# Opening RMS norm and first value tiles reworked to run per token tile, with the gain applied before the transpose

A Trainium2 kernel in raw Bass, reviewed for correctness before it was run.

## The reference

~~~python
import jax
import jax.numpy as jnp
from jax import lax
import numpy as np
D_MODEL = 1024
BATCH = 1
SEQ = 1024
DEPTH = 1
LRU_WIDTH = D_MODEL
LRU_BLOCK_W = 256
LRU_BLOCKS = LRU_WIDTH // LRU_BLOCK_W
CONV_W = 4
LRU_C = 8.0
N_HEADS = 8
HEAD_DIM = D_MODEL // N_HEADS
ATTN_WIDTH = N_HEADS * HEAD_DIM
Q_BLOCK = 128
N_GROUPS = 4
EXPERTS_PER_GROUP = 8
N_EXPERTS = N_GROUPS * EXPERTS_PER_GROUP
TOP_K = 2
D_EXPERT = D_MODEL // 2
ROUTE_BLOCK = 128
EPS = 1e-6
IN_WIDTHS = (LRU_WIDTH, LRU_WIDTH, ATTN_WIDTH, ATTN_WIDTH, ATTN_WIDTH, N_HEADS, D_MODEL, D_MODEL)
IN_WIDTH = sum(IN_WIDTHS)
kernel_name = 'hybrid_rglru_fox_hmoe'
def rms_norm(x, g):
    x32 = x.astype(jnp.float32)
    y = x32 * lax.rsqrt(jnp.mean(x32 * x32, axis=-1, keepdims=True) + EPS)
    return (y * g.astype(jnp.float32)).astype(x.dtype)
def causal_depthwise_conv(x, w, b):
    y = lax.conv_general_dilated(
        x, w[:, None, :].astype(x.dtype), window_strides=(1,),
        padding=[(CONV_W - 1, 0)], dimension_numbers=('NWC', 'WIO', 'NWC'),
        feature_group_count=x.shape[-1])
    return y + b.astype(x.dtype)
def _linear_recurrence_combine(e1, e2):
    a1, b1 = e1
    a2, b2 = e2
    return a1 * a2, a2 * b1 + b2
def rg_lru(xc, w_a, b_a, w_x, b_x, lam):
    B, S, C = xc.shape
    xb = xc.reshape(B, S, LRU_BLOCKS, LRU_BLOCK_W)
    r = jax.nn.sigmoid(jnp.einsum('bsnc,ncd->bsnd', xb, w_a).reshape(B, S, C).astype(jnp.float32) + b_a.astype(jnp.float32))
    i = jax.nn.sigmoid(jnp.einsum('bsnc,ncd->bsnd', xb, w_x).reshape(B, S, C).astype(jnp.float32) + b_x.astype(jnp.float32))
    log_a = -LRU_C * r * jax.nn.softplus(-lam.astype(jnp.float32))
    a = jnp.exp(log_a)
    mult = jnp.sqrt(-jnp.expm1(2.0 * log_a))
    b = mult * i * xc.astype(jnp.float32)
    _, h = lax.associative_scan(_linear_recurrence_combine, (a, b), axis=1)
    return h.astype(xc.dtype)
def forgetting_attention(q, k, v, log_f):
    B, S, H, Dh = q.shape
    scale = Dh ** -0.5
    c = jnp.cumsum(log_f, axis=1).transpose(0, 2, 1)
    outs = []
    for qb in range(S // Q_BLOCK):
        lo = qb * Q_BLOCK
        hi = lo + Q_BLOCK
        s = jnp.einsum('bqhd,bkhd->bhqk', q[:, lo:hi], k[:, :hi], preferred_element_type=jnp.float32) * scale
        s = s + c[:, :, lo:hi, None] - c[:, :, None, :hi]
        causal = jnp.arange(hi)[None, :] <= (lo + jnp.arange(Q_BLOCK))[:, None]
        s = jnp.where(causal, s, -jnp.inf)
        p = jax.nn.softmax(s, axis=-1)
        outs.append(jnp.einsum('bhqk,bkhd->bqhd', p.astype(v.dtype), v[:, :hi]))
    return jnp.concatenate(outs, axis=1).reshape(B, S, H * Dh)
def parallel_mixer(u, w_in, conv_w, conv_b, w_rg_a, b_rg_a, w_rg_x, b_rg_x, lam, b_forget,
                   w_lru_out, w_attn_out, w_out):
    B, S, _ = u.shape
    z = u @ w_in
    split_points = np.cumsum(IN_WIDTHS)[:-1].tolist()
    xr, gr, q, k, v, fl, m_lru, m_attn = jnp.split(z, split_points, axis=-1)
    h = rg_lru(causal_depthwise_conv(xr, conv_w, conv_b), w_rg_a, b_rg_a, w_rg_x, b_rg_x, lam)
    y_lru = (h * jax.nn.gelu(gr)) @ w_lru_out
    log_f = jax.nn.log_sigmoid(fl.astype(jnp.float32) + b_forget.astype(jnp.float32))
    o = forgetting_attention(q.reshape(B, S, N_HEADS, HEAD_DIM), k.reshape(B, S, N_HEADS, HEAD_DIM),
                             v.reshape(B, S, N_HEADS, HEAD_DIM), log_f)
    y_attn = o @ w_attn_out
    merged = jax.nn.sigmoid(m_lru) * y_lru + jax.nn.sigmoid(m_attn) * y_attn
    return merged @ w_out
def hierarchical_moe(xn, w_rg, b_rg, w_re, b_re, w1, w3, w2):
    B, S, D = xn.shape
    T = B * S
    xt = xn.reshape(T, D)
    g_logits = (xt @ w_rg).astype(jnp.float32) + b_rg.astype(jnp.float32)
    g_prob = jax.nn.softmax(g_logits, axis=-1)
    _, g_sel = lax.top_k(g_logits, 1)
    p_group = jnp.take_along_axis(g_prob, g_sel, axis=1)
    e_logits = ((xt @ w_re).astype(jnp.float32) + b_re.astype(jnp.float32)).reshape(T, N_GROUPS, EXPERTS_PER_GROUP)
    e_in_group = jnp.take_along_axis(e_logits, g_sel[:, :, None], axis=1)[:, 0]
    top_v, top_i = lax.top_k(e_in_group, TOP_K)
    comb_w = p_group * jax.nn.softmax(top_v, axis=-1)
    expert = g_sel * EXPERTS_PER_GROUP + top_i
    N = T * TOP_K
    flat_e = expert.reshape(N)
    flat_w = comb_w.reshape(N)
    flat_t = jnp.arange(N) // TOP_K
    order = jnp.argsort(flat_e, stable=True)
    sorted_e = flat_e[order]
    counts = jnp.bincount(flat_e, length=N_EXPERTS)
    padded = ((counts + ROUTE_BLOCK - 1) // ROUTE_BLOCK) * ROUTE_BLOCK
    pad_end = jnp.cumsum(padded)
    pad_start = pad_end - padded
    seg_start = jnp.cumsum(counts) - counts
    dest = pad_start[sorted_e] + jnp.arange(N) - seg_start[sorted_e]
    n_blocks = (N + N_EXPERTS * (ROUTE_BLOCK - 1) + ROUTE_BLOCK - 1) // ROUTE_BLOCK
    P = n_blocks * ROUTE_BLOCK
    slot_tok = jnp.full((P,), T, dtype=jnp.int32).at[dest].set(flat_t[order].astype(jnp.int32))
    slot_w = jnp.zeros((P,), xn.dtype).at[dest].set(flat_w[order].astype(xn.dtype))
    blk_expert = jnp.minimum(jnp.searchsorted(pad_end, jnp.arange(n_blocks) * ROUTE_BLOCK, side='right'), N_EXPERTS - 1)
    x_pad = jnp.concatenate([xt, jnp.zeros((1, D), xt.dtype)], axis=0)
    def expert_block(args):
        tok, e = args
        xb = x_pad[tok]
        hb = jax.nn.silu(xb @ w1[e]) * (xb @ w3[e])
        return hb @ w2[e]
    y = lax.map(expert_block, (slot_tok.reshape(n_blocks, ROUTE_BLOCK), blk_expert)).reshape(P, D)
    out = jnp.zeros((T + 1, D), xn.dtype).at[slot_tok].add(y * slot_w[:, None])[:T]
    return out.reshape(B, S, D)
def setup_inputs(seed: int = 0) -> dict:
    key = jax.random.key(seed)
    ks = jax.random.split(key, 23)
    f32 = jnp.float32
    def nrm(k, shape, fan_in):
        return jax.random.normal(k, shape, f32) * (fan_in ** -0.5)
    u = jax.random.uniform(ks[9], (DEPTH, LRU_WIDTH), f32, minval=0.9, maxval=0.999)
    a0 = u ** (1.0 / LRU_C)
    return {
        'x': jax.random.normal(ks[0], (BATCH, SEQ, D_MODEL), f32),
        'g_mix': 1.0 + 0.05 * jax.random.normal(ks[1], (DEPTH, D_MODEL), f32),
        'w_in': nrm(ks[2], (DEPTH, D_MODEL, IN_WIDTH), D_MODEL),
        'conv_w': nrm(ks[3], (DEPTH, CONV_W, LRU_WIDTH), CONV_W),
        'conv_b': 0.02 * jax.random.normal(ks[4], (DEPTH, LRU_WIDTH), f32),
        'w_rg_a': nrm(ks[5], (DEPTH, LRU_BLOCKS, LRU_BLOCK_W, LRU_BLOCK_W), LRU_BLOCK_W),
        'b_rg_a': 0.02 * jax.random.normal(ks[6], (DEPTH, LRU_WIDTH), f32),
        'w_rg_x': nrm(ks[7], (DEPTH, LRU_BLOCKS, LRU_BLOCK_W, LRU_BLOCK_W), LRU_BLOCK_W),
        'b_rg_x': 0.02 * jax.random.normal(ks[8], (DEPTH, LRU_WIDTH), f32),
        'lru_lambda': jnp.log(a0) - jnp.log1p(-a0),
        'b_forget': 2.0 + 0.1 * jax.random.normal(ks[10], (DEPTH, N_HEADS), f32),
        'w_lru_out': nrm(ks[11], (DEPTH, LRU_WIDTH, D_MODEL), LRU_WIDTH),
        'w_attn_out': nrm(ks[12], (DEPTH, ATTN_WIDTH, D_MODEL), ATTN_WIDTH),
        'w_out': nrm(ks[13], (DEPTH, D_MODEL, D_MODEL), D_MODEL),
        'g_ffn': 1.0 + 0.05 * jax.random.normal(ks[14], (DEPTH, D_MODEL), f32),
        'w_route_group': nrm(ks[15], (DEPTH, D_MODEL, N_GROUPS), D_MODEL),
        'b_route_group': 0.01 * jax.random.normal(ks[16], (DEPTH, N_GROUPS), f32),
        'w_route_expert': nrm(ks[17], (DEPTH, D_MODEL, N_EXPERTS), D_MODEL),
        'b_route_expert': 0.01 * jax.random.normal(ks[18], (DEPTH, N_EXPERTS), f32),
        'w_exp_gate': nrm(ks[19], (DEPTH, N_EXPERTS, D_MODEL, D_EXPERT), D_MODEL),
        'w_exp_up': nrm(ks[20], (DEPTH, N_EXPERTS, D_MODEL, D_EXPERT), D_MODEL),
        'w_exp_down': nrm(ks[21], (DEPTH, N_EXPERTS, D_EXPERT, D_MODEL), D_EXPERT),
        'g_final': 1.0 + 0.05 * jax.random.normal(ks[22], (D_MODEL,), f32),
    }
def reference(x, g_mix, w_in, conv_w, conv_b, w_rg_a, b_rg_a, w_rg_x, b_rg_x, lru_lambda, b_forget,
              w_lru_out, w_attn_out, w_out, g_ffn, w_route_group, b_route_group, w_route_expert,
              b_route_expert, w_exp_gate, w_exp_up, w_exp_down, g_final):
    for l in range(DEPTH):
        u = rms_norm(x, g_mix[l])
        x = x + parallel_mixer(u, w_in[l], conv_w[l], conv_b[l], w_rg_a[l], b_rg_a[l], w_rg_x[l], b_rg_x[l],
                               lru_lambda[l], b_forget[l], w_lru_out[l], w_attn_out[l], w_out[l])
        v = rms_norm(x, g_ffn[l])
        x = x + hierarchical_moe(v, w_route_group[l], b_route_group[l], w_route_expert[l], b_route_expert[l],
                                 w_exp_gate[l], w_exp_up[l], w_exp_down[l])
    return rms_norm(x, g_final)
_drawn_inputs = setup_inputs
def setup_inputs(seed=0):
    import zlib
    import numpy as np
    out = dict(_drawn_inputs(seed))
    spreads = {}
    factors = {'b_rg_a': 24.215,
     'b_rg_x': 7.984,
     'b_forget': 120.216,
     'b_route_group': 5.589,
     'b_route_expert': 3.73}
    for name, (base, spread) in spreads.items():
        noise = np.random.default_rng([zlib.crc32(name.encode()), seed]).standard_normal(out[name].shape)
        drawn = base * np.exp(spread * noise) if base else spread * noise
        out[name] = jnp.asarray(drawn.astype(out[name].dtype))
    for name, factor in factors.items():
        out[name] = (out[name] * factor).astype(out[name].dtype)
    return out
~~~

## The kernel before

This version passed the check below.

Parts that the change does not touch are left out, as marked.

~~~python
from collections import namedtuple
import concourse.bass as bass
from concourse import mybir
F32 = mybir.dt.float32
F32R = mybir.dt.float32r
I32 = mybir.dt.int32
ALU = mybir.AluOpType
ACT = mybir.ActivationFunctionType
AX = mybir.AxisListType
P = 128
D = 1024
T = 1024
KD = D // P
NT = T // P
HALF = 512
NH = 8
HD = D // NH
WB = 256
CONV_W = 4
LRU_C = 8.0
EPS = 1e-6
NG = 4
EG = 8
NE = NG * EG
FE = 512
XR, GR, QC, KC, VC, FL, ML, MA = 0, D, 2 * D, 3 * D, 4 * D, 5 * D, 5 * D + NH, 6 * D + NH
NEG = -3.0e38
SCALE = (1.0, -HD ** -0.5)
HALVED = [(kind, i) for kinds in ("KQ", "G", "LA") for i in range(D // WB) for kind in kinds]
NBLOCKS, NQK = len(HALVED), 2 * (D // WB)
RING = 11
USED = ("A11", "S1", "S2", "A12", "S3", "S4", "A22")
MADE = ("A11", "S1", "S2", "A12", "A22", "S3", "S4")
SUMS = ("S1", "S2", "S4", "S3")
DIRECT = {"A11": 0, "A12": 1, "A22": 3}
BANKS, FIRST_BANK = 6, 4
O_ORDER = (2, 3, 0, 1, 6, 4, 5, 7)
VALUE_USE = (0, 0, 1 + D // WB // 2, 1 + D // WB // 2)
PW, PB, PBA, PBX, PS, PN, NPRM = 0, 4, 5, 6, 7, 8, 9
BLK = 96
MOST = -(-T // BLK)
MAXX = 2 * T // BLK + 2 * T // BLK % 2
RAW, SPLIT = 12, 3
RUN, DOWN_RUN = 2, 1
SLOTS = (NE + MAXX) * BLK
# ... lines 46 to 64 left out
class Kernel:
    def __init__(self, nc, ins, out):
# ... lines 67 to 69 left out
        dram = lambda name, shape, dt=F32: nc.dram_tensor(name, shape, dt).ap()
# ... lines 71 to 123 left out
        self.ps = [nc.alloc_psum_tensor(f"ps{t}", [P, 2 * HALF], F32) for t in range(4)]
    def sem(self, name):
        self.stage_sems.append(self.nc.alloc_semaphore(name))
# ... lines 127 to 132 left out
    def work(self):
        return Map(self.nc, self.work_start, self.high)
    def load_block(self, eng, s, p, src):
        if type(p) is not int or p > 0:
            eng.wait_ge(self.w_used[s], p)
        eng.dma_start(self.w_raw[s][:, :, :], src).then_inc(self.w_loaded[s], 16)
    def split_hi(self, act, s, p):
        act.wait_ge(self.w_loaded[s], 16 * (p + 1))
        act.wait_ge(self.w_used[s], p)
        act.activation(self.w_h[s][:, :, :], self.w_raw[s][:, :, :], ACT.Copy).then_inc(self.w_hi[s], 1)
    def split_lo(self, dve, s, p):
        dve.wait_ge(self.w_hi[s], p + 1)
        dve.tensor_tensor(self.w_l[s][:, :, :], self.w_raw[s][:, :, :], self.w_h[s][:, :, :].bitcast(F32),
                          ALU.subtract).then_inc(self.w_lo[s], 1)
    def w_block(self, w, col):
        return w.rearrange("(k p) n -> p k n", p=P)[:, :, bass.ds(col, WB)]
    def product(self, pe, ps, s, c, chunks_in=None, by_half=False, order=range(KD), first_in=None, only=range(KD)):
# ... lines 150 to 154 left out
                pe.wait_ge(chunks_in, n + 1)
            for w, u, first, last in ((wh, self.uh, n == 0, False), (wh, self.ul, False, False),
                                      (wl, self.uh, False, n == KD - 1)):
                for h in (half,) if by_half else range(2):
                    mm = pe.matmul(ps[:, h * HALF:(h + 1) * HALF], w[:, k, :], u[:, k, h * HALF:(h + 1) * HALF],
                                   start=first, stop=last)
        return mm
    def product_rows(self, pe, ps, s, tile, uh, ul, ks=range(KD)):
        rows = slice(tile * P, (tile + 1) * P)
        for k in ks:
            for u, w, first, last in ((uh, self.w_h, k == 0, False), (uh, self.w_l, False, False),
                                      (ul, self.w_h, False, k == KD - 1)):
                mm = pe.matmul(ps, u[:, k, rows], w[s][:, k, :], start=first, stop=last)
        return mm
    def norm_in(self):
        nc, k_ = self.nc, self
        self.halves_map()
        work = self.work()
        st = self.first_st
        square = work.put("na_square", [P, D])
        total = work.put("na_total", [P, NT])
        mean = work.put("na_mean", [P, NT])
        rstd = work.put("na_rstd", [P, NT])
        power = work.put("na_power", [P, NT])
        n_rows = (CONV_W + 6) * KD
        rows = work.put("na_rows", [n_rows, P])
        e, w1, dw, ln, eq = (work.put(f"na_{n}", [P, KD]) for n in ("e", "w1", "dw", "ln", "eq"))
        x_loaded = [self.sem(f"na_x{t}") for t in range(NT)]
        prm_loaded, prm_mm, prm_turned = self.sem("na_prm"), self.sem("na_prm_mm"), self.sem("na_prm_turned")
        consts = self.sem("na_consts")
        squared, averaged, powered, scaled = (self.sem(f"na_{n}") for n in ("squared", "averaged", "powered", "scaled"))
        turned, high, low = self.sem("na_turned"), self.sem("na_high"), self.sem("na_low")
        self.u_low = low
        sp_exp, sp_one, sp_ln, own = (self.sem(f"na_{n}") for n in ("sp_exp", "sp_one", "sp_ln", "own"))
        self.softplus_own = own
        xt = self.mix
        ins = self.ins
        vectors = [ins["conv_w"]] + [ins[n] for n in ("conv_b", "b_rg_a", "b_rg_x", "lru_lambda", "g_mix", "g_ffn")]
        turn = k_.ps[3][:, HALF:HALF + n_rows]
        chunk = lambda k: k_.ps[1 + k % 4 // 2][:, k % 2 * HALF:(k % 2 + 1) * HALF]
        turn_v = turn.rearrange("p (v k) -> p k v", k=KD)
        def sync(sp):
            for h in range(2):
                for t in range(4 * h, 4 * h + 4):
                    sp.dma_start(xt[:, t, :], k_.x[t * P:(t + 1) * P, :]).then_inc(x_loaded[t], 16)
                k_.load_block(sp, h, 0, k_.w_block(k_.w_in, VC + WB * h))
                if h == 0:
                    row = 0
                    for src in vectors:
                        if src is vectors[0]:
                            n, flat = CONV_W * KD, src.rearrange("a j (k p) -> (a j k) p", p=P)
                        else:
                            n, flat = KD, src.rearrange("a (k p) -> (a k) p", p=P)
                        sp.dma_start(rows[row:row + n, :], flat).then_inc(prm_loaded, 16)
                        row += n
        def scalar(act):
            def squares(ts):
                for t in ts:
                    act.wait_ge(x_loaded[t], 16)
                    act.activation(square[:, :], xt[:, t, :], ACT.Square,
                                   accum_out=total[:, t:t + 1]).then_inc(squared, 1)
                    act.wait_ge(squared, t + 1)
            def high_part(h, ks):
                for k in ks:
                    act.wait_ge(turned, h * KD + k + 1)
                    act.activation(k_.uh[:, k, h * HALF:(h + 1) * HALF], chunk(k), ACT.Copy,
                                   scale=k_.gm[:, k:k + 1]).then_inc(high, 1)
            squares(range(4))
            k_.split_hi(act, 0, 0)
            act.wait_ge(prm_turned, 2)
            high_part(0, range(KD))
            squares(range(4, NT))
            k_.value_high(act, 0, 0, st)
            high_part(1, range(4))
            k_.value_high(act, 0, 1, st)
            high_part(1, range(4, KD))
            k_.value_high(act, 0, 2, st)
            act.activation(e[:, :], k_.prm[:, :, PS], ACT.Exp, scale=-1.0).then_inc(sp_exp, 1)
            act.wait_ge(sp_one, 1)
            act.activation(ln[:, :], w1[:, :], ACT.Ln).then_inc(sp_ln, 1)
            k_.value_high(act, 0, 3, st)
        def gpsimd(pool):
            pool.memset(power[:, :], -0.5).then_inc(consts, 1)
            pool.memset(k_.ones[:, :], 1.0).then_inc(consts, 1)
            pool.wait_ge(consts, 2)
            pool.affine_select(out=k_.ident[:, :], in_=k_.ones[:, :], compare_op=ALU.is_equal, fill=0.0,
                               base=0, pattern=[[-1, P]], channel_multiplier=1).then_inc(consts, 1)
            pool.affine_select(out=k_.stri[:, :], in_=k_.ones[:, :], compare_op=ALU.is_gt, fill=0.0,
                               base=0, pattern=[[1, P]], channel_multiplier=-1).then_inc(consts, 1)
            for t in range(NT):
                pool.wait_ge(averaged, t + 1)
                pool.tensor_tensor(rstd[:, t:t + 1], mean[:, t:t + 1], power[:, t:t + 1], ALU.pow).then_inc(powered, 1)
        def tensor(pe):
            pe.wait_ge(consts, 4)
            pe.wait_ge(prm_loaded, 16 * len(vectors))
            pe.transpose(turn, rows[:, :], k_.ident[0:n_rows, 0:n_rows]).then_inc(prm_mm, 1)
            def turn_half(h, ks):
                pe.wait_ge(scaled, 4 * h + 4)
                for k in ks:
                    n = h * KD + k
                    if n >= 4:
                        pe.wait_ge(low, n - 3)
                    for t in range(4):
                        mm = pe.transpose(chunk(k)[:, t * P:(t + 1) * P],
                                          xt[:, 4 * h + t, k * P:(k + 1) * P], k_.ident[:, :])
                    mm.then_inc(turned, 1)
            turn_half(0, range(KD))
            pe.wait_ge(prm_turned, 3)
            pe.wait_ge(low, KD)
            for t in range(4):
                k_.value_tile(pe, 0, t)
                if t in (1, 2):
                    turn_half(1, range(4 * t - 4, 4 * t))
        def vector(dve):
            steps = Steps(dve, own)
            def scale(t):
                dve.wait_ge(powered, t + 1)
                dve.tensor_scalar(xt[:, t, :], xt[:, t, :], rstd[:, t:t + 1], None, ALU.mult).then_inc(scaled, 1)
            def scales(ts):
                for t in ts:
                    dve.wait_ge(squared, t + 1)
                    dve.tensor_scalar(mean[:, t:t + 1], total[:, t:t + 1], 1.0 / D, EPS, ALU.mult, ALU.add).then_inc(averaged, 1)
                    if t > ts[0]:
                        scale(t - 1)
                scale(ts[-1])
            def low_part(h, ks):
                for k in ks:
                    dve.wait_ge(high, h * KD + k + 1)
                    dve.scalar_tensor_tensor(out=k_.ul[:, k, h * HALF:(h + 1) * HALF],
                                             in0=chunk(k), scalar=k_.gm[:, k:k + 1],
                                             in1=k_.uh[:, k, h * HALF:(h + 1) * HALF].bitcast(F32),
                                             op0=ALU.mult, op1=ALU.subtract).then_inc(low, 1)
            scales(range(4))
            dve.wait_ge(prm_mm, 1)
            dve.tensor_copy(k_.prm[:, :, 0:PN], turn_v[:, :, 0:PN]).then_inc(prm_turned, 1)
            dve.tensor_copy(k_.gm[:, :], turn[:, PN * KD:(PN + 1) * KD]).then_inc(prm_turned, 1)
            dve.tensor_copy(k_.gf[:, :], turn[:, (PN + 1) * KD:(PN + 2) * KD]).then_inc(prm_turned, 1)
            k_.split_lo(dve, 0, 0)
            low_part(0, range(KD))
            scales(range(4, NT))
            k_.value_low(dve, 0, 0, st)
            low_part(1, range(4))
            k_.value_low(dve, 0, 1, st)
            low_part(1, range(4, KD))
            k_.value_low(dve, 0, 2, st)
            dve.wait_ge(sp_exp, 1)
            dve.tensor_scalar(w1[:, :], e[:, :], 1.0, None, ALU.add).then_inc(sp_one, 1)
            dve.wait_ge(sp_one, 1)
            steps.did(dve.tensor_scalar(dw[:, :], w1[:, :], -1.0, None, ALU.add))
            steps.did(dve.tensor_scalar(eq[:, :], dw[:, :], 0.0, None, ALU.is_equal))
            steps.did(dve.tensor_tensor(dw[:, :], dw[:, :], eq[:, :], ALU.add))
            steps.did(dve.reciprocal(dw[:, :], dw[:, :]))
            dve.wait_ge(sp_ln, 1)
            steps.did(dve.tensor_tensor(eq[:, :], eq[:, :], ln[:, :], ALU.add))
            steps.did(dve.tensor_tensor(eq[:, :], eq[:, :], dw[:, :], ALU.mult))
            steps.did(dve.tensor_tensor(eq[:, :], eq[:, :], e[:, :], ALU.mult))
            dve.tensor_scalar(k_.prm[:, :, PS], eq[:, :], LRU_C / 2, None, ALU.mult).then_inc(own, 1)
            dve.tensor_scalar(k_.prm[:, :, PN], eq[:, :], -LRU_C, None, ALU.mult).then_inc(own, 1)
            k_.value_low(dve, 0, 3, st)
        return Programs(sync, gpsimd, tensor, scalar, vector)
    def halves_map(self):
        turned = Map(self.nc, self.work_start - 4 * KD * T, self.high)
        self.t_h, self.t_l = ([turned.put(f"wn_t{n}{part}", [P, KD // 2, HALF], F32R) for n in range(1, 5)] for part in "hl")
        self.halves_at = turned.at
        same = Map(self.nc, self.work_start - 4 * KD * T, self.high)
        self.t_spare, self.t_full = ([same.put(f"wn_t{n}{part}", [P, KD // 2, HALF]) for n in range(1, 5)] for part in ("spare", "full"))
# ... lines 321 to 342 left out
    def part_high(self, act, n, name):
# ... lines 344 to 348 left out
        else:
            act.wait_ge(self.summed, 4 * n + SUMS.index(name) + 1)
        act.activation(self.a_h[self.piece_at(n, name) % RING][:, :, :], self.piece_source(n, name), ACT.Copy).then_inc(self.a_hi, 1)
    def part_low(self, dve, n, name):
        if n == NBLOCKS:
# ... lines 354 to 370 left out
    def value_ps(self, t):
        return (self.ps[3], self.ps[0])[t % 4 // 2][:, t % 2 * HALF:t % 2 * HALF + WB]
    def value_tile(self, pe, i, t):
        s, p = i % 2, VALUE_USE[i]
        n = NT * i + t
# ... lines 376 to 380 left out
        mm.then_inc(self.w_first[s] if t == 0 else self.w_used[s] if t == NT - 1 else self.v_mm, 1)
    def value_high(self, act, i, t, st):
        s, p = i % 2, VALUE_USE[i]
        n = NT * i + t
# ... lines 385 to 388 left out
        if n >= 4:
            act.wait_ge(self.v_stored[n // 2 % 2], 64 * (n // 4))
        act.activation(st[0][:, t % 4, :], self.value_ps(t), ACT.Copy).then_inc(self.v_hi, 1)
    def value_low(self, dve, i, t, st):
        n = NT * i + t
        dve.wait_ge(self.v_hi, n + 1)
# ... lines 395 to 413 left out
    def first_values(self):
# ... lines 415 to 428 left out
                "loaded", "hi", "lo", "mm", "sized", "turned", "abs", "exp", "one", "ln", "own", "zero", "log", "sum_mm",
                "sum_out", "sum_turned"))
        t_made, t_hi = self.sem("wn_t_made"), self.t_hi
        f_ps = k_.ps[2][0:NH, :]
        rows_ps, sum_ps, bias_ps = k_.ps[1][:, 0:NT * NH], k_.ps[1][:, HALF:HALF + NH * NT], k_.ps[1][0:NH * NT, P:2 * P]
        flat = lambda v: v[:, :, :].rearrange("p h t -> p (h t)")
        w_c = (k_.w_first, k_.w_used)
        T1, T2, T3, T4 = range(4)
        def sync(sp):
            sp.dma_start(f_raw[:, :, :], k_.w_in.rearrange("(k p) n -> p k n", p=P)[:, :, FL:FL + NH])\
                .then_inc(f_loaded, 16)
            sp.dma_start(b_f[:, :], k_.ins["b_forget"].rearrange("a h -> h a")).then_inc(f_loaded, 16)
            for t in range(0, NT, 2):
                k_.value_store(sp, 0, t, st)
            sp.wait_ge(k_.w_used[0], p0 + 1)
            k_.load_quarters(sp, 0)
            for t in range(0, NT - 2, 2):
                k_.value_store(sp, 1, t, st)
        def gpsimd(pool):
            pool.memset(before[:, :, 0], 0.0).then_inc(zero_set, 1)
        def tensor(pe):
            pe.wait_ge(k_.u_low, 2 * KD)
            for t in range(4, NT):
                k_.value_tile(pe, 0, t)
            pe.wait_ge(f_lo, 1)
            for k in range(KD):
                for w, u, first, last in ((f_h, k_.uh, k == 0, False), (f_h, k_.ul, False, False),
                                          (f_l, k_.uh, False, k == KD - 1)):
                    for h in range(2):
                        mm = pe.matmul(f_ps[:, h * HALF:(h + 1) * HALF], w[:, k, :],
                                       u[:, k, h * HALF:(h + 1) * HALF], start=first, stop=last)
            mm.then_inc(f_mm, 1)
            for t in range(3):
                k_.value_tile(pe, 1, t)
            pe.wait_ge(sized, 1)
            for t in range(NT):
                mm = pe.transpose(rows_ps[:, t * NH:(t + 1) * NH], f[:, t * P:(t + 1) * P], k_.ident[0:NH, 0:NH])
            mm.then_inc(f_turned, 1)
            for t in range(3, NT - 1):
                k_.value_tile(pe, 1, t)
            pe.wait_ge(log_out, NT)
            pe.matmul(sum_ps, k_.stri[:, :], flat(fr), start=True, stop=False)
            pe.matmul(sum_ps, k_.ones[:, :], flat(before), start=False, stop=True).then_inc(sum_mm, 1)
            k_.value_tile(pe, 1, NT - 1)
            pe.wait_ge(sum_out, 1)
            pe.transpose(bias_ps, flat(c_sum), k_.ident[:, :]).then_inc(sum_turned, 1)
        def scalar(act):
            def turned_high(n, made):
                act.wait_ge(t_made, made)
                act.activation(k_.t_h[n][:, :, :], k_.t_full[n][:, :, :], ACT.Copy).then_inc(t_hi, 1)
            act.wait_ge(f_loaded, 32)
            act.activation(f_h[:, :, :], f_raw[:, :, :], ACT.Copy).then_inc(f_hi, 1)
            k_.split_hi(act, 1, p0)
            for t in range(4, NT):
# ... lines 483 to 489 left out
            turned_high(T4, 8)
            act.wait_ge(abs_out, 1)
            act.activation(e[:, :, :], e[:, :, :], ACT.Exp, scale=-1.0).then_inc(d_exp, 1)
            act.wait_ge(one, 1)
            act.activation(eq[:, :, :], w1[:, :, :], ACT.Ln).then_inc(d_ln, 1)
            for t in range(3, NT):
                k_.value_high(act, 1, t, st)
                if t in (5, 6):
                    k_.part_high(act, 0, MADE[t - 5])
            act.wait_ge(sum_turned, 1)
            act.activation(bias[:, :], bias_ps, ACT.Copy).then_inc(bias_out, 1)
        def vector(dve):
            steps, made = Steps(dve, own), Steps(dve, t_made)
            def combine(out, a, b, op):
                made.did(dve.tensor_tensor(out, a, b, op))
            def turned_low(n, order):
                dve.wait_ge(t_hi, order)
                dve.tensor_tensor(k_.t_l[n][:, :, :], full(n), k_.t_h[n][:, :, :].bitcast(F32), ALU.subtract)
            full = lambda n: k_.t_full[n][:, :, :]
            spare = lambda n: k_.t_spare[n][:, :, :]
            u = lambda part, kk, th: k_.quarter(part, kk, th).bitcast(F32)
            dve.wait_ge(k_.u_low, 2 * KD)
            dve.wait_ge(k_.softplus_own, 9)
            dve.wait_ge(f_hi, 1)
            dve.tensor_tensor(f_l[:, :, :], f_raw[:, :, :], f_h[:, :, :].bitcast(F32), ALU.subtract).then_inc(f_lo, 1)
            combine(spare(T3), u(k_.uh, 0, 1), u(k_.ul, 0, 1), ALU.add)
            k_.split_lo(dve, 1, p0)
            k_.value_low(dve, 0, 4, st)
            combine(spare(T4), u(k_.uh, 1, 1), u(k_.ul, 1, 1), ALU.add)
            k_.value_low(dve, 0, 5, st)
            combine(full(T1), spare(T3), u(k_.uh, 0, 0), ALU.subtract)
            k_.value_low(dve, 0, 6, st)
            combine(full(T1), full(T1), u(k_.ul, 0, 0), ALU.subtract)
            k_.value_low(dve, 0, 7, st)
            combine(full(T2), spare(T4), full(T1), ALU.subtract)
            combine(full(T3), spare(T4), spare(T3), ALU.subtract)
            turned_low(T1, 1)
            combine(full(T4), u(k_.uh, 1, 0), full(T2), ALU.subtract)
            combine(full(T4), full(T4), u(k_.ul, 1, 0), ALU.add)
            dve.wait_ge(f_mm, 1)
            dve.tensor_scalar(f[:, :], f_ps, b_f[:, :], None, ALU.add).then_inc(sized, 1)
            k_.value_low(dve, 1, 0, st)
            turned_low(T3, 2)
# ... lines 533 to 563 left out
            dve.wait_ge(sum_mm, 1)
            dve.tensor_tensor(flat(c_sum), sum_ps, flat(fr), ALU.add).then_inc(sum_out, 1)
            k_.value_low(dve, 1, 6, st)
            k_.part_low(dve, 0, MADE[1])
            k_.value_low(dve, 1, 7, st)
        return Programs(sync, gpsimd, tensor, scalar, vector)
    def halves(self):
# ... lines 571 to 585 left out
        FINAL, JOINED = (C11, C22, C12, C21), (2, 6, 7, 5)
        READ = {"S2": 1, "A12": 2, "S3": 3, "S1": 5, "S4": 6, "A22": 7}
# ... lines 588 to 591 left out
        def sync(sp):
            def store(n, q):
# ... lines 594 to 600 left out
                else:
                    sp.wait_ge(final, 4 * n + FINAL.index(q) + 1)
                    rows = k_.gelu_d if kind == "G" else k_.sig_d["LA".index(kind)]
                    sp.dma_start(rows[2 * i + c][:, cols], quad(st_l, q).bitcast(F32)).then_inc(stored[q], 16)
            def load(n):
                sp.wait_ge(a_lo, 7 * n - 7 + MADE.index("A22") + 1)
# ... lines 607 to 652 left out
        def scalar(act):
            def copy(n):
                product_done(act, n, "A11")
                if n > 0:
                    act.wait_ge(stored[C11], 16 * k_.quads_until(n))
                act.activation(quad(st_l, C11).bitcast(F32), bank(n, "A11"), ACT.Copy).then_inc(copied, 1)
            def finish(n, q):
                act.wait_ge(added, 7 * n + JOINED[q])
                result = quad(st_l, q).bitcast(F32)
                if n < NQK:
                    if n > 0:
                        act.wait_ge(stored[q], 16 * k_.quads_until(n))
                    act.activation(quad(st_h, q), result, ACT.Copy, scale=scale_of(n)).then_inc(final, 1)
                else:
                    act.activation(result, result, ACT.Gelu_apprx_tanh if HALVED[n][0] == "G" else ACT.Sigmoid).then_inc(final, 1)
# ... lines 668 to 734 left out
    def lru_value(self):
# ... lines 736 to 855 left out
        def scalar(act):
            def xr_copy(i, c):
                act.wait_ge(w_c[c][i % 2], pair_of(i) + 1)
                if i > 0:
                    act.wait_ge(conv, 2 * (i - 1) + c + 1)
                act.activation(xr[:, c, pad:pad + T], in_ps[c][:, :], ACT.Copy).then_inc(xr_out[c], 1)
            def gates_high(i):
                act.wait_ge(rg_loaded, 32 * (i + 1))
                if i > 0:
                    act.wait_ge(gate_mm[1], 2 * i)
                act.activation(rg_h[:, :, :, :], rg_raw[:, :, :, :], ACT.Copy).then_inc(rg_hi, 1)
            def conv_high(i, c):
                act.wait_ge(conv, 2 * i + c + 1)
                if i > 0:
                    act.wait_ge(gate_mm[1], 2 * i)
                act.activation(xc_h[:, c, :], xc[:, c, :], ACT.Copy).then_inc(xch_done, 1)
            def values(i, *tiles):
                for t in tiles:
# ... lines 874 to 883 left out
            for i in range(turns):
# ... lines 885 to 887 left out
                for m in range(2):
# ... lines 889 to 894 left out
                    act.wait_ge(gate_mm[0], 2 * i + m + 1)
                    act.activation(a_of(i, m), gate_ps[0][:, :], ACT.Sigmoid, bias=prm(i, m, PBA)).then_inc(gate_out[0], 1)
                    act.wait_ge(gate_mm[1], 2 * i + m + 1)
                    act.activation(i_of(i, m), gate_ps[1][:, :], ACT.Sigmoid, bias=prm(i, m, PBX)).then_inc(gate_out[1], 1)
                for m in range(2):
                    act.wait_ge(gate_out[0], 2 * i + m + 1)
                    act.activation(k_.mix[:, 2 * i + m, :], a_of(i, m), ACT.Tanh, scale=prm(i, m, PS)).then_inc(t_done, 1)
                if i < turns - 1:
                    gates_high(i + 1)
                    conv_high(i + 1, 0)
                values(2, *{turns - 2: (0,), turns - 1: (4,)}.get(i, ()))
                for m in range(2):
                    act.wait_ge(t_done, 2 * i + m + 1)
                    act.activation(a_of(i, m), a_of(i, m), ACT.Exp, scale=prm(i, m, PN)).then_inc(a_done, 1)
                if i < turns - 1:
                    conv_high(i + 1, 1)
                values(2, *{turns - 2: (1,), turns - 1: (5,)}.get(i, ()))
                both = k_.mix[:, 2 * i:2 * i + 2, :]
                act.activation(both, both, ACT.Sqrt).then_inc(root, 1)
                values(2, *{turns - 2: (2, 3), turns - 1: (6, 7)}.get(i, ()))
                if i < turns - 1:
# ... lines 916 to 920 left out
            for k in range(KD):
                act.wait_ge(mixed, k + 1)
                act.activation(k_.uh[:, k, 0:HALF], k_.mix[:, k, 0:HALF], ACT.Copy).then_inc(k_.mix_hi, 1)
                if k in (1, 3, 6):
                    k_.value_high(act, 3, {1: 5, 3: 6, 6: 7}[k], vst)
        def vector(dve):
# ... lines 927 to 946 left out
            def recur(i, m):
                a, b, rt = a_of(i, m), i_of(i, m), k_.mix[:, 2 * i + m, :]
                dve.wait_ge(a_done, 2 * i + m + 1)
                dve.wait_ge(root, i + 1)
                steps.did(dve.scalar_tensor_tensor(out=rt, in0=a, scalar=1.0, in1=rt, op0=ALU.add, op1=ALU.mult))
                steps.did(dve.tensor_tensor(b, b, rt, ALU.mult))
# ... lines 953 to 997 left out
    def branch_out(self, branch):
# ... lines 999 to 1088 left out
        def scalar(act):
            if branch == 0:
                act.wait_ge(k_.w_used[1], p0)
            for n in range(KD):
                if branch == 1:
                    k_.o_high(act, n)
                else:
                    act.activation(k_.uh[:, n, new], k_.mix[:, n, new], ACT.Copy).then_inc(in_hi, 1)
            def mixed_high(i, s, c):
                if branch == 1 and (i, s, c) != (n_pairs - 1, 1, 1):
                    n = 4 * i + 2 * s + c
                    act.wait_ge(gated[s][c], i + 1)
                    act.activation(k_.mix_h[:, n, :], k_.mix[:, n, :], ACT.Copy).then_inc(mix_hi, 1)
            for i in range(n_pairs):
                k_.split_hi(act, 1, p0 + i)
# ... lines 1104 to 1153 left out
    def load_head_bias(self, eng, i, c):
        eng.dma_start(self.at_bias[c][:, :], self.bias_d[2 * i + c].partition_broadcast(P)).then_inc(self.bias_in[c], 16)
    def load_head_v(self, eng, i, c):
        for part in range(2):
# ... lines 1158 to 1169 left out
    def o_high(self, act, n):
        k = O_ORDER[n]
        act.wait_ge(self.o_in[k % 4], 16 * (k // 4 + 1))
        act.wait_ge(self.pv_mm, 2 * NH - (n < 2))
        act.activation(self.uh[:, k, :], self.o_stage[k][:, :], ACT.Copy).then_inc(self.o_hi, 1)
    def o_low(self, dve, n):
        k = O_ORDER[n]
# ... lines 1177 to 1179 left out
    def attention(self):
# ... lines 1181 to 1190 left out
        AHEAD = 4
# ... lines 1192 to 1203 left out
        TURNED = 3
# ... lines 1205 to 1207 left out
        VALUES = 8
# ... lines 1209 to 1227 left out
        def sync(sp):
# ... lines 1229 to 1234 left out
            def inverses(i, c, g):
                sp.wait_ge(inverted, tiles * i + NT * c + 8 - 4 * g)
                rows = k_.inv_d[4 * i + 2 * c + g]
                sp.dma_start(rows, inv[c][:, 4 * g:4 * g + 4]).then_inc(inv_stored[g], 16)
                sp.wait_ge(inv_stored[g], 16 * (2 * i + c + 1))
                later(sp, o_out, 4 * i + 2 * c - g)
                sp.dma_start(inv_b[g][:, :], rows.rearrange("p b -> (p b)").partition_broadcast(P)).then_inc(inv_in[g], 16)
            def head(i, c, first=False, last=False):
                inverses(i, c, 1)
# ... lines 1244 to 1286 left out
        def tensor(pe):
            def scores(i, n):
# ... lines 1289 to 1299 left out
                mm.then_inc(s_mm, 1)
            def turn(i, n):
                pe.wait_ge(exped, tiles * i + n + 1)
                if type(i) is int and (i, n) == (0, 0):
# ... lines 1304 to 1336 left out
        def scalar(act):
            def high(i, n):
                for st in of_tile[n]:
                    act.wait_ge(t_mm, len(parts) * i + st + 1)
                    later(act, pv_mm, 4 * i + n // 4 - 1)
                    act.activation(piece(pt_h, st), turned(st).rearrange("p (k q) -> p k q", q=P),
                                   ACT.Copy).then_inc(hi, 1)
            def exponent(i, n):
                keys = (block_of(n) + 1) * P
                act.wait_ge(least, tiles * i + n + 1)
                act.activation(sb[n % NT][:, 0:keys], sb[n % NT][:, 0:keys], ACT.Exp, scale=-1.0,
                               bias=small[:, n % 2, 0:1], accum_out=small[:, n % 2, 1:2]).then_inc(exped, 1)
            def step(i, n):
                if n < tiles:
# ... lines 1351 to 1365 left out
        def vector(dve):
            def low(i, n):
                for st in of_tile[n]:
                    dve.wait_ge(hi, len(parts) * i + st + 1)
# ... lines 1370 to 1379 left out
            def step(i, n):
# ... lines 1381 to 1386 left out
                if before:
                    _, m = before
                    at = block_of(m)
                    dve.reciprocal(inv[m // NT][:, at:at + 1], small[:, m % 2, 1:2]).then_inc(inverted, 1)
                if n < tiles:
                    c, keys = n // NT, (block_of(n) + 1) * P
                    dve.tensor_tensor_reduce(out=sb[n % NT][:, 0:keys], in0=k_.ps[n % 2][:, 0:keys],
                                             in1=bias[c][:, 0:keys], scale=1.0, scalar=-NEG, op0=ALU.add,
                                             op1=ALU.min, accum_out=small[:, n % 2, 0:1]).then_inc(least, 1)
                if (tile := back(i, n, VALUES)) and tile[1] % 4 == 3:
                    output(tile[0], tile[1] // 4)
# ... lines 1398 to 1410 left out
    def project_first(self):
        nc, k_, ins = self.nc, self, self.ins
        p0, self.pairs = self.pairs, self.pairs + 1
        PIECE = 16 * HALF
# ... lines 1415 to 1440 left out
        NL, NX = NG + NE, MAXX
# ... lines 1442 to 1473 left out
        def sync(sp):
# ... lines 1475 to 1477 left out
            rows = lambda w: w[0].rearrange("(k p) n -> p k n", p=P)
            sp.dma_start(b_r[:, 0:NG], ins["b_route_group"][0].partition_broadcast(P)).then_inc(const_in, 16)
            sp.dma_start(b_r[:, NG:NL], ins["b_route_expert"][0].partition_broadcast(P)).then_inc(const_in, 16)
            sp.dma_start(w_r[:, :, 0:NG], rows(ins["w_route_group"])).then_inc(const_in, 16)
            sp.dma_start(w_r[:, :, NG:NL], rows(ins["w_route_expert"])).then_inc(const_in, 16)
            for s in range(2):
                sp.dma_start(q_raw[:, s, :, :], k_.w_block(weights, WB * (2 + s))).then_inc(q_in[s], 16)
            sp.wait_ge(zeroed, 1)
            sp.dma_start(k_.slots_d.rearrange("(p n) a -> p (n a)", p=BLK), zeros[:, :]).then_inc(filled, 16)
            sp.wait_ge(filled, 16)
        def gpsimd(pool):
            pool.wait_ge(k_.w_used[1], p0)
            pool.memset(power[:, :], -0.5).then_inc(consts, 1)
            pool.memset(zeros[:, :], 0).then_inc(zeroed, 1)
            iota = lambda out, pattern, base, step: pool.iota(
                out, pattern, base=base, channel_multiplier=step,
                allow_small_or_imprecise_dtypes=True).then_inc(consts, 1)
            iota(i_grp[:, :, :], [[0, 2], [1, NG]], 100, 0)
            iota(i_grp0[:, :, :], [[0, 2], [1, NG]], 0, 0)
# ... lines 1497 to 1501 left out
            iota(slot_no[:, :], [[1, BLK]], 0, 0)
            pool.memset(before_t[:, 0, :], 0.0).then_inc(consts, 1)
        def tensor(pe):
            def first_columns(s, t, ks):
                mm = k_.product_rows(pe, k_.ps[t % 4][:, 0:WB], s, t, k_.mix_h, k_.mix_l, ks)
                if ks[-1] == KD - 1:
# ... lines 1508 to 1524 left out
        def scalar(act):
            act.wait_ge(k_.ao_gated[1][1], k_.n_pairs)
            act.activation(k_.mix_h[:, KD - 1, :], k_.mix[:, KD - 1, :], ACT.Copy).then_inc(in_hi, 1)
            k_.split_hi(act, 1, p0)
            for s in range(2):
                act.wait_ge(q_in[s], 16)
                act.activation(q_h[:, s, :, :], q_raw[:, s, :, :], ACT.Copy).then_inc(q_hi[s], 1)
        def vector(dve):
            dve.wait_ge(in_hi, 1)
# ... lines 1534 to 1556 left out
            dve.wait_ge(weighted, 1)
            dve.wait_ge(consts, 10)
            for s in range(2):
                dve.wait_ge(q_lo[s], 1)
        def rest():
# ... lines 1562 to 1569 left out
            def sync(sp):
                sp.dma_start(g_b[:, :], ins["g_ffn"][0].partition_broadcast(P)).then_inc(g_in, 16)
                sp.wait_ge(rows_mm, NT)
                for m in range(4):
                    k_.load_piece(sp, (0, 0, m), ("gate", "up")[m // 2], m % 2, 0, True)
            def gpsimd(pool):
# ... lines 1576 to 1578 left out
                for t in range(NT):
                    pool.wait_ge(averaged, t + 1)
                    pool.tensor_tensor(rstd[:, t:t + 1], mean[:, t:t + 1], power[:, t:t + 1], ALU.pow).then_inc(powered, 1)
                pool.wait_ge(rows_mm, NT)
                iota(limit[:, :, :], [[0, NE], [BLK, MOST - 1]], BLK, 0, late_consts)
# ... lines 1584 to 1591 left out
            def tensor(pe):
                def rows_product(t, ks):
                    if ks[0] == 0 and t >= 2:
                        pe.wait_ge(rows_added, t - 1)
# ... lines 1596 to 1825 left out
    def experts(self):
# ... lines 1827 to 1848 left out
        EARLY, LATER, SURPLUS = range(3)
# ... lines 1850 to 1857 left out
        ROOT = D ** -0.5
# ... lines 1859 to 2109 left out
        def vector(dve):
# ... lines 2111 to 2139 left out
            LAST = BLK * (NE - 1)
# ... lines 2141 to 2264 left out
NAMES = ("x", "g_mix", "w_in", "conv_w", "conv_b", "w_rg_a", "b_rg_a", "w_rg_x", "b_rg_x", "lru_lambda", "b_forget",
         "w_lru_out", "w_attn_out", "w_out", "g_ffn", "w_route_group", "b_route_group", "w_route_expert",
         "b_route_expert", "w_exp_gate", "w_exp_up", "w_exp_down", "g_final")
def kernel(**inputs):
# ... lines 2269 to 2273 left out
    ins = {name: nc.dram_tensor(name, a.shape, mybir.dt.from_np(a.dtype), kind="ExternalInput").ap()
           for name, a in arrays.items()}
    out = nc.dram_tensor("out", (T, D), F32, kind="ExternalOutput").ap()
# ... lines 2277 to 2280 left out
~~~

## The change

The opening norm is pipelined by tiles of 128 tokens instead of two halves of 512, so that transposes, splits and the first value products can start after the first one or two tiles of `x`. The inverse root moves from GpSimd's `pow` to a ScalarE `Sqrt` followed by a VectorE `reciprocal`, with an early dummy `Sqrt` to bring in the table. The gain `g_mix` is broadcast over partitions and multiplied into the rows with `rstd`, so the high and low parts become a plain copy and a subtraction over a whole [P, 8, 128] tile. The parameter transpose moves to the end of the stage, and the two later waits on `u_low` change from `2 * KD` to `NT`.

~~~diff
--- before.py
+++ after.py
@@ -172,132 +172,129 @@
         work = self.work()
         st = self.first_st
         square = work.put("na_square", [P, D])
         total = work.put("na_total", [P, NT])
-        mean = work.put("na_mean", [P, NT])
         rstd = work.put("na_rstd", [P, NT])
-        power = work.put("na_power", [P, NT])
+        eps, warm = work.put("na_eps", [P, 1]), work.put("na_warm", [P, 1])
         n_rows = (CONV_W + 6) * KD
         rows = work.put("na_rows", [n_rows, P])
         e, w1, dw, ln, eq = (work.put(f"na_{n}", [P, KD]) for n in ("e", "w1", "dw", "ln", "eq"))
+        g_b = work.put("na_g", [P, D])
         x_loaded = [self.sem(f"na_x{t}") for t in range(NT)]
-        prm_loaded, prm_mm, prm_turned = self.sem("na_prm"), self.sem("na_prm_mm"), self.sem("na_prm_turned")
+        g_loaded, prm_loaded, prm_mm, prm_turned = (self.sem("na_" + n) for n in ("g_in", "prm", "prm_mm", "prm_turned"))
         consts = self.sem("na_consts")
-        squared, averaged, powered, scaled = (self.sem(f"na_{n}") for n in ("squared", "averaged", "powered", "scaled"))
+        squared, rooted, inverted, scaled = (self.sem(f"na_{n}") for n in ("squared", "rooted", "inverted", "scaled"))
         turned, high, low = self.sem("na_turned"), self.sem("na_high"), self.sem("na_low")
         self.u_low = low
         sp_exp, sp_one, sp_ln, own = (self.sem(f"na_{n}") for n in ("sp_exp", "sp_one", "sp_ln", "own"))
         self.softplus_own = own
         xt = self.mix
         ins = self.ins
         vectors = [ins["conv_w"]] + [ins[n] for n in ("conv_b", "b_rg_a", "b_rg_x", "lru_lambda", "g_mix", "g_ffn")]
-        turn = k_.ps[3][:, HALF:HALF + n_rows]
-        chunk = lambda k: k_.ps[1 + k % 4 // 2][:, k % 2 * HALF:(k % 2 + 1) * HALF]
+        chunks = lambda t: k_.ps[1 + t % 2][:, :]
+        by_chunk = lambda ps: ps.rearrange("p (k n) -> p k n", n=P)
+        tokens = lambda u, t: u[:, :, t * P:(t + 1) * P]
+        turn = chunks(NT)[:, 0:n_rows]
         turn_v = turn.rearrange("p (v k) -> p k v", k=KD)
         def sync(sp):
-            for h in range(2):
-                for t in range(4 * h, 4 * h + 4):
-                    sp.dma_start(xt[:, t, :], k_.x[t * P:(t + 1) * P, :]).then_inc(x_loaded[t], 16)
-                k_.load_block(sp, h, 0, k_.w_block(k_.w_in, VC + WB * h))
-                if h == 0:
-                    row = 0
-                    for src in vectors:
-                        if src is vectors[0]:
-                            n, flat = CONV_W * KD, src.rearrange("a j (k p) -> (a j k) p", p=P)
-                        else:
-                            n, flat = KD, src.rearrange("a (k p) -> (a k) p", p=P)
-                        sp.dma_start(rows[row:row + n, :], flat).then_inc(prm_loaded, 16)
-                        row += n
+            def rows_in(t):
+                sp.dma_start(xt[:, t, :], k_.x[t * P:(t + 1) * P, :]).then_inc(x_loaded[t], 16)
+            rows_in(0)
+            sp.dma_start(g_b[:, :], ins["g_mix"][0].partition_broadcast(P)).then_inc(g_loaded, 16)
+            rows_in(1)
+            k_.load_block(sp, 0, 0, k_.w_block(k_.w_in, VC))
+            for t in range(2, NT):
+                rows_in(t)
+            row = 0
+            for src in vectors:
+                if src is vectors[0]:
+                    n, flat = CONV_W * KD, src.rearrange("a j (k p) -> (a j k) p", p=P)
+                else:
+                    n, flat = KD, src.rearrange("a (k p) -> (a k) p", p=P)
+                sp.dma_start(rows[row:row + n, :], flat).then_inc(prm_loaded, 16)
+                row += n
+            k_.load_block(sp, 1, 0, k_.w_block(k_.w_in, VC + WB))
         def scalar(act):
-            def squares(ts):
-                for t in ts:
-                    act.wait_ge(x_loaded[t], 16)
-                    act.activation(square[:, :], xt[:, t, :], ACT.Square,
-                                   accum_out=total[:, t:t + 1]).then_inc(squared, 1)
-                    act.wait_ge(squared, t + 1)
-            def high_part(h, ks):
-                for k in ks:
-                    act.wait_ge(turned, h * KD + k + 1)
-                    act.activation(k_.uh[:, k, h * HALF:(h + 1) * HALF], chunk(k), ACT.Copy,
-                                   scale=k_.gm[:, k:k + 1]).then_inc(high, 1)
-            squares(range(4))
+            def root(t):
+                act.wait_ge(x_loaded[t], 16)
+                act.activation(square[:, :], xt[:, t, :], ACT.Square,
+                               accum_out=total[:, t:t + 1]).then_inc(squared, 1)
+                act.wait_ge(squared, t + 1)
+                act.activation(rstd[:, t:t + 1], total[:, t:t + 1], ACT.Sqrt, scale=1.0 / D, bias=eps[:, :]).then_inc(rooted, 1)
+            def high_part(t):
+                act.wait_ge(turned, t + 1)
+                act.activation(tokens(k_.uh, t), by_chunk(chunks(t)), ACT.Copy).then_inc(high, 1)
+            act.wait_ge(consts, 2)
+            act.activation(warm[:, :], eps[:, :], ACT.Sqrt)
+            root(0)
+            root(1)
+            high_part(0)
             k_.split_hi(act, 0, 0)
-            act.wait_ge(prm_turned, 2)
-            high_part(0, range(KD))
-            squares(range(4, NT))
-            k_.value_high(act, 0, 0, st)
-            high_part(1, range(4))
-            k_.value_high(act, 0, 1, st)
-            high_part(1, range(4, KD))
-            k_.value_high(act, 0, 2, st)
+            high_part(1)
+            for t in range(2, NT, 2):
+                root(t)
+                root(t + 1)
+                k_.value_high(act, 0, t // 2 - 1, st)
+                high_part(t)
+                high_part(t + 1)
+            k_.value_high(act, 0, 3, st)
+            act.wait_ge(prm_turned, 1)
             act.activation(e[:, :], k_.prm[:, :, PS], ACT.Exp, scale=-1.0).then_inc(sp_exp, 1)
             act.wait_ge(sp_one, 1)
             act.activation(ln[:, :], w1[:, :], ACT.Ln).then_inc(sp_ln, 1)
-            k_.value_high(act, 0, 3, st)
         def gpsimd(pool):
-            pool.memset(power[:, :], -0.5).then_inc(consts, 1)
+            pool.memset(eps[:, :], EPS).then_inc(consts, 1)
             pool.memset(k_.ones[:, :], 1.0).then_inc(consts, 1)
             pool.wait_ge(consts, 2)
             pool.affine_select(out=k_.ident[:, :], in_=k_.ones[:, :], compare_op=ALU.is_equal, fill=0.0,
                                base=0, pattern=[[-1, P]], channel_multiplier=1).then_inc(consts, 1)
             pool.affine_select(out=k_.stri[:, :], in_=k_.ones[:, :], compare_op=ALU.is_gt, fill=0.0,
                                base=0, pattern=[[1, P]], channel_multiplier=-1).then_inc(consts, 1)
-            for t in range(NT):
-                pool.wait_ge(averaged, t + 1)
-                pool.tensor_tensor(rstd[:, t:t + 1], mean[:, t:t + 1], power[:, t:t + 1], ALU.pow).then_inc(powered, 1)
         def tensor(pe):
+            def turn_rows(t):
+                pe.wait_ge(scaled, t + 1)
+                if t >= 2:
+                    pe.wait_ge(low, t - 1)
+                for k in range(KD):
+                    mm = pe.transpose(chunks(t)[:, k * P:(k + 1) * P], xt[:, t, k * P:(k + 1) * P], k_.ident[:, :])
+                mm.then_inc(turned, 1)
             pe.wait_ge(consts, 4)
+            for t in range(0, NT, 2):
+                turn_rows(t)
+                turn_rows(t + 1)
+                pe.wait_ge(low, t // 2 + 1)
+                k_.value_tile(pe, 0, t // 2)
+            pe.wait_ge(low, NT - 1)
             pe.wait_ge(prm_loaded, 16 * len(vectors))
             pe.transpose(turn, rows[:, :], k_.ident[0:n_rows, 0:n_rows]).then_inc(prm_mm, 1)
-            def turn_half(h, ks):
-                pe.wait_ge(scaled, 4 * h + 4)
-                for k in ks:
-                    n = h * KD + k
-                    if n >= 4:
-                        pe.wait_ge(low, n - 3)
-                    for t in range(4):
-                        mm = pe.transpose(chunk(k)[:, t * P:(t + 1) * P],
-                                          xt[:, 4 * h + t, k * P:(k + 1) * P], k_.ident[:, :])
-                    mm.then_inc(turned, 1)
-            turn_half(0, range(KD))
-            pe.wait_ge(prm_turned, 3)
-            pe.wait_ge(low, KD)
-            for t in range(4):
-                k_.value_tile(pe, 0, t)
-                if t in (1, 2):
-                    turn_half(1, range(4 * t - 4, 4 * t))
         def vector(dve):
             steps = Steps(dve, own)
             def scale(t):
-                dve.wait_ge(powered, t + 1)
-                dve.tensor_scalar(xt[:, t, :], xt[:, t, :], rstd[:, t:t + 1], None, ALU.mult).then_inc(scaled, 1)
-            def scales(ts):
-                for t in ts:
-                    dve.wait_ge(squared, t + 1)
-                    dve.tensor_scalar(mean[:, t:t + 1], total[:, t:t + 1], 1.0 / D, EPS, ALU.mult, ALU.add).then_inc(averaged, 1)
-                    if t > ts[0]:
-                        scale(t - 1)
-                scale(ts[-1])
-            def low_part(h, ks):
-                for k in ks:
-                    dve.wait_ge(high, h * KD + k + 1)
-                    dve.scalar_tensor_tensor(out=k_.ul[:, k, h * HALF:(h + 1) * HALF],
-                                             in0=chunk(k), scalar=k_.gm[:, k:k + 1],
-                                             in1=k_.uh[:, k, h * HALF:(h + 1) * HALF].bitcast(F32),
-                                             op0=ALU.mult, op1=ALU.subtract).then_inc(low, 1)
-            scales(range(4))
+                dve.wait_ge(rooted, t + 1)
+                dve.reciprocal(rstd[:, t:t + 1], rstd[:, t:t + 1]).then_inc(inverted, 1)
+                dve.wait_ge(inverted, t + 1)
+                dve.scalar_tensor_tensor(out=xt[:, t, :], in0=xt[:, t, :], scalar=rstd[:, t:t + 1], in1=g_b[:, :],
+                                         op0=ALU.mult, op1=ALU.mult).then_inc(scaled, 1)
+            def low_part(t):
+                dve.wait_ge(high, t + 1)
+                dve.tensor_tensor(tokens(k_.ul, t), by_chunk(chunks(t)), tokens(k_.uh, t).bitcast(F32),
+                                  ALU.subtract).then_inc(low, 1)
+            dve.wait_ge(g_loaded, 16)
+            scale(0)
+            scale(1)
+            low_part(0)
+            k_.split_lo(dve, 0, 0)
+            low_part(1)
+            for t in range(2, NT, 2):
+                scale(t)
+                scale(t + 1)
+                k_.value_low(dve, 0, t // 2 - 1, st)
+                low_part(t)
+                low_part(t + 1)
             dve.wait_ge(prm_mm, 1)
             dve.tensor_copy(k_.prm[:, :, 0:PN], turn_v[:, :, 0:PN]).then_inc(prm_turned, 1)
             dve.tensor_copy(k_.gm[:, :], turn[:, PN * KD:(PN + 1) * KD]).then_inc(prm_turned, 1)
             dve.tensor_copy(k_.gf[:, :], turn[:, (PN + 1) * KD:(PN + 2) * KD]).then_inc(prm_turned, 1)
-            k_.split_lo(dve, 0, 0)
-            low_part(0, range(KD))
-            scales(range(4, NT))
-            k_.value_low(dve, 0, 0, st)
-            low_part(1, range(4))
-            k_.value_low(dve, 0, 1, st)
-            low_part(1, range(4, KD))
-            k_.value_low(dve, 0, 2, st)
             dve.wait_ge(sp_exp, 1)
             dve.tensor_scalar(w1[:, :], e[:, :], 1.0, None, ALU.add).then_inc(sp_one, 1)
             dve.wait_ge(sp_one, 1)
             steps.did(dve.tensor_scalar(dw[:, :], w1[:, :], -1.0, None, ALU.add))
@@ -446,9 +443,9 @@
                 k_.value_store(sp, 1, t, st)
         def gpsimd(pool):
             pool.memset(before[:, :, 0], 0.0).then_inc(zero_set, 1)
         def tensor(pe):
-            pe.wait_ge(k_.u_low, 2 * KD)
+            pe.wait_ge(k_.u_low, NT)
             for t in range(4, NT):
                 k_.value_tile(pe, 0, t)
             pe.wait_ge(f_lo, 1)
             for k in range(KD):
@@ -507,9 +504,9 @@
                 dve.tensor_tensor(k_.t_l[n][:, :, :], full(n), k_.t_h[n][:, :, :].bitcast(F32), ALU.subtract)
             full = lambda n: k_.t_full[n][:, :, :]
             spare = lambda n: k_.t_spare[n][:, :, :]
             u = lambda part, kk, th: k_.quarter(part, kk, th).bitcast(F32)
-            dve.wait_ge(k_.u_low, 2 * KD)
+            dve.wait_ge(k_.u_low, NT)
             dve.wait_ge(k_.softplus_own, 9)
             dve.wait_ge(f_hi, 1)
             dve.tensor_tensor(f_l[:, :, :], f_raw[:, :, :], f_h[:, :, :].bitcast(F32), ALU.subtract).then_inc(f_lo, 1)
             combine(spare(T3), u(k_.uh, 0, 1), u(k_.ul, 0, 1), ALU.add)
~~~

## The check

The check is the build for the chip, then a run in the instruction-level simulator with its race detector on. The run must end, and the outputs must be finite and agree with the reference within bounds. The ways it can end:

A. it passes
B. a data race: two accesses to the same memory (SBUF, PSUM or DRAM) that nothing orders, a PSUM bank conflict among them
C. a semaphore race: a wait that different increments can meet, or an increment or clear that is not ordered with a wait and can change what the wait sees
D. deadlock or hang: instructions wait on each other for ever, whether the build finds the cycle, the simulator stops, or the run times out
E. NaN or inf turns up in an output or on the way
F. wrong values: finite, but they differ from the reference by more than the check allows
G. a read of memory that was never written or still holds another tile's data, or an access out of bounds
H. the build refuses the kernel: no space, an operand or instruction that the hardware rules do not allow, or a check of the builder such as low-precision accumulation
I. the chip stops the program with an error

## The review, before the run

**PSUM `ps[1]`/`ps[2]` (highest risk).** `chunks(t)` alternates between the two tensors. `turn_rows(t)` waits `low >= t - 1`, so the low part of tile t-2, the last reader of that tensor, is done. ScalarE reads after `turned >= t + 1` and VectorE after `high >= t + 1`, so the three engines take each bank in turn. Eight transposes of 128 columns fill all 1024 columns.

`turn` is now `chunks(8)`, which is `ps[1]`. PE waits `low >= NT - 1` = 7, so tile 6, the last user of `ps[1]`, is finished; tile 7 is in `ps[2]`. Value tiles 0 to 3 use `ps[3]` and `ps[0]`, so no accumulation group shares a bank with a transpose.

In the next stage `f_ps` overwrites `ps[2]` after `u_low >= 8`. `rows_ps` overwrites `ps[1]` after `sized`, a VectorE increment issued after all three parameter copies. The old PE wait `prm_turned >= 3` is gone, so this rests on VectorE finishing in order. The old code already leaves `turned_low` without an increment.

**Counts.**
- `low`, `high`, `turned` and `scaled` each reach 8, and both shown users of `u_low` now wait for `NT`.
- `prm_loaded` gets 7 × 16, matching `16 * len(vectors)`.
- `own` still gets 7 + 2 = 9.
- `consts >= 2` on ScalarE needs both memsets, since Pool holds the other two increments behind the same wait.
- `prm_turned >= 1` covers the `prm` copy that `Exp` reads.

**Deadlock.**
- Value tile 0 needs `low >= 1` and presumably the low weight part. `split_lo` follows `low_part(0)`, and ScalarE's `split_hi` follows `high_part(0)`.
- Each loop trip runs two roots on ScalarE before `value_high`, and two scales on VectorE before `value_low`. PE, by its own program order, has issued value tile j before the next pair of transposes needs scaled rows.
- At t=6, `turn_rows(6)` needs `scaled >= 7` and `low >= 5`, and `turn_rows(7)` needs `low >= 6`. VectorE delivers both from tiles already turned.
- At the tail, `low >= 7`, `prm_mm`, `prm_turned`, `sp_exp`, `sp_one`, `sp_ln` form a chain with no cycle.

**`uh`/`ul`.** Value tile j reads tokens j·128 to j·128+127 for all k, exactly what high and low part j write; PE waits `low >= j + 1`. Later tiles write interleaved but disjoint bytes. The passing version already relies on exact strided overlap: two unordered DMAs write `w_r[:, :, 0:NG]` and `w_r[:, :, NG:NL]`.

**Row statistics.** `square` is rewritten only after `squared >= t + 1`. `Sqrt` reads `total` after that same wait. VectorE inverts `rstd` in place after `rooted`, and waits `inverted` before using it as a pointer scalar. The Trainium skill's VectorE page says such a same-engine dependence needs a wait, and it is there. The in-place scaling of `xt` follows ScalarE's Square through `rooted`, and PE reads it after `scaled`.

**SBUF overlap.** `g_b` adds 4 KiB, so the work area ends near work_start + 9 KiB, under `t_full[T1]` and the first bytes of `t_full[T2]`. VectorE writes those only after `u_low >= 8` and `softplus_own >= 9`, when `g_b`, `rows`, `eps`, `ln` and `square` have had their last use. `st` and the next stage's lasting buffers coexist with `t_full`, so they should lie outside this range. `warm` is written once and never read; later ScalarE increments order it.

**Shapes and rules.** Out and in are both [P, 8, 128]. One VectorE input is in PSUM. Reads across two banks have precedents in `xr_copy` and attention. `partition_broadcast` is used the same way for `g_ffn`. The `F32R` outputs keep their producers.

**Numerics.** sqrt(total/D + EPS), then the reciprocal, matches the reference. The gain is applied once, since the high copy lost its `scale` and the low part its `gm` multiply. Differences stay at rounding size.

**Least trust.** The left-out lines deserve the least trust: another wait on `u_low` for `2 * KD` would hang, and the placement of `f_raw`, loaded with no wait, is not shown. `halves_at` strongly suggests it sits past `t_l`.

A 88%, B 4%, C 1%, D 3%, E 0.5%, F 1.5%, G 0.5%, H 1%, I 0.5%.

Forecast: A

## The result

The version passed the check. It also gave the right result on a Trainium2 chip.

## Why

The version passed and gave the right result on a Trainium2 chip. No run with a part left out is shown, so every slip below is not run and is argued from the code.

**Ping-pong in `ps[1]` and `ps[2]`.** `chunks(t)` picks `ps[1 + t % 2]`, so tile t reuses what tile t-2 held. ScalarE reads after `act.wait_ge(turned, t + 1)`. VectorE reads after `dve.wait_ge(high, t + 1)`. PE returns after `pe.wait_ge(low, t - 1)`. On VectorE `low_part(t - 2)` also stands before `scale(t)`, so `scaled >= t + 1` implies the same order through VectorE's queue order; the pairing is guarded twice.

**Parameter transpose.** `turn` is `chunks(NT)`, hence `ps[1][:, 0:80]`, last used by tile 6. Here `pe.wait_ge(low, NT - 1)` does real work. The strongest earlier PE waits shown on these two semaphores are `low >= 6` and `scaled >= 8`, and `scale(7)` precedes `low_part(6)` on VectorE. Without that line PE could write the bank while ScalarE or VectorE still read tile 6. The move out of `ps[3]` also matters: `value_ps(5)` uses the old bank, and no shown PE wait holds value tile 5 until the copies counted by `prm_turned` are done.

**Hand-over of `ps[1]` to the next stage.** `rows_ps` is `ps[1][:, 0:64]`, exactly the columns of the `prm` copy. That copy is ordered by semaphores: `prm_turned >= 1`, then `sp_exp`, then VectorE reaches `f_lo`, on which PE waits. The `gm` and `gf` copies read columns 64 to 79, which share the bank but not the columns, and so still need an order. They precede the `sized` increment in VectorE's queue.

**First value tiles.** `pe.wait_ge(low, t // 2 + 1)` binds only in the first trip, where PE has no earlier wait on `low`. The later trips already hold at least that count from `turn_rows(t + 1)`. The high part is covered because each `low_part` follows its `high`.

**Counts of `low`.** The semaphore now reaches 8 instead of 16. Both shown waits on `u_low` became `NT`. One left at `2 * KD` would have waited for ever.

**No cycle.** In VectorE's trip t=2, `value_low(0, 0)` stands after `scale(3)` and before `low_part(2)`. It waits for ScalarE's `value_high` of tile 0, which stands after `root(3)`. That needs PE's value tile 0, which stands before `turn_rows(2)`. The PE tile waits on `low >= 1`, which VectorE posts before trip 2. So each wait points to earlier work, and the later trips repeat the shape.

**Row statistics.** `act.wait_ge(consts, 2)` needs both memsets, so `eps` is written before it serves as bias. Without it, unwritten bytes could be read. `dve.wait_ge(inverted, t + 1)` stands between the in-place reciprocal and its use as a pointer scalar. The Trainium skill's "VectorE: DVE Perf Modes" page reports a `[P,1]` result of `tensor_reduce`, used as such an operand by the very next VectorE op, read stale on trn2 when no semaphore separates the two.

**Numbers.** The gain enters once, in `scale`; the `scale=k_.gm` of the high copy and the `gm` multiply of the low part both went. Leaving both, or the low part's alone, would have applied `g_mix` twice in the sum of the two parts. Square root then reciprocal replaces `pow` within the check's bounds.

**Not settled.** How `Map` places buffers, the waits inside `value_tile`, some of those inside `value_high`, and the place of `f_raw` are in lines left out. The pass says they hold, not by which line.

## On a chip

The Trainium skill's "ScalarE: Activation LUTs" page gives `Sqrt` a loose generation budget and a measured error of up to 58 ULP on [1,2), and this version newly puts `Sqrt` under every row's opening norm. Here the chip run came out right, so that error did no harm on the inputs used; the first point rests on the skill page, the second on the run reported above.

## The review in hindsight

The forecast was right. The deciding step was the trace of PSUM ownership together with the counts: "PE waits `low >= NT - 1` = 7, so tile 6, the last user of `ps[1]`, is finished", and both shown waits on `u_low` matched against eight increments.

One step was weaker than it needed to be. On the hand-over to `rows_ps` the review said "this rests on VectorE finishing in order" and leaned on `turned_low` carrying no increment, whose readers are not shown. The column numbers give more. `rows_ps` covers columns 0 to 63, the `prm` copy's own columns, and that copy is ordered through `prm_turned`, `sp_exp` and `f_lo`. Only the `gm` and `gf` copies, at columns 64 to 79 of the same bank, depend on queue order alone.

The review also did not sort binding waits from redundant ones. `low >= t - 1` is already implied by `scaled` through VectorE's queue order, whereas `low >= NT - 1` is not.

## What to carry to other kernels

When a stage is cut into different pieces, recount each semaphore that a later stage waits on, since its final value can change with the number of pieces. When a scratch region moves to another PSUM bank, list the last reader before it and the first writer after it, with banks as well as column ranges, and find the wait for each; engines on disjoint columns of one bank can still collide. Where a value is computed and then used as a per-partition scalar on the same engine, look for a semaphore wait between the two.
